# A change to a kernel

A Trainium2 kernel in Tile for eight cores. Each change is traced through the code before it is run; then its result is given, and at the end why.

## The inputs

From the reference program:

~~~python
D_MODEL = 1024
BATCH = 1
SEQ = 256
DEPTH = 2
N_A_LAYERS = DEPTH // 2
N_B_LAYERS = DEPTH - N_A_LAYERS
RMS_EPS = 1e-6
GATED_NORM_EPS = 1e-5
SSM_EXPAND = 2
SSM_D_INNER = SSM_EXPAND * D_MODEL
SSM_HEAD_DIM = 64
SSM_N_HEADS = SSM_D_INNER // SSM_HEAD_DIM
SSM_N_GROUPS = 8
SSM_D_STATE = 128
SSM_CONV = 4
SSM_CHUNK = 128
SSM_CONV_DIM = SSM_D_INNER + 2 * SSM_N_GROUPS * SSM_D_STATE
SSM_IN_DIM = SSM_D_INNER + SSM_CONV_DIM + SSM_N_HEADS
ATT_PATTERNS = ((128, 1), (512, 4), (2048, 16))
ATT_N_GROUPS = len(ATT_PATTERNS)
ATT_HEAD_DIM = 128
ATT_HEADS_PER_GROUP = 8
ATT_KV_HEADS_PER_GROUP = 2
ATT_Q_DIM = ATT_N_GROUPS * ATT_HEADS_PER_GROUP * ATT_HEAD_DIM
ATT_KV_DIM = ATT_N_GROUPS * ATT_KV_HEADS_PER_GROUP * ATT_HEAD_DIM
ATT_OUT_DIM = ATT_HEADS_PER_GROUP * ATT_HEAD_DIM
ROPE_DIM = ATT_HEAD_DIM // 4
ROPE_THETA = 500000.0
FFN_DIM = 2816
FFN_CONV = 3
kernel_name = 'yoco_mamba2_dilated_attn_hybrid'
~~~

The reference program's inputs, by name, type and shape, before any split over the cores:

~~~text
x: bfloat16 [1, 256, 1024]
a_norm: bfloat16 [1, 1024]
ssm_w_in: bfloat16 [1, 1024, 6176]
ssm_conv_w: bfloat16 [1, 4, 4096]
ssm_conv_b: bfloat16 [1, 4096]
ssm_dt_bias: bfloat16 [1, 32]
ssm_a_log: bfloat16 [1, 32]
ssm_d: bfloat16 [1, 32]
ssm_norm: bfloat16 [1, 2048]
ssm_w_out: bfloat16 [1, 2048, 1024]
kv_norm: bfloat16 [1024]
w_kv: bfloat16 [1024, 1536]
b_norm: bfloat16 [1, 1024]
att_w_q: bfloat16 [1, 1024, 3072]
att_w_o: bfloat16 [1, 1024, 1024]
ffn_norm: bfloat16 [2, 1024]
ffn_w_up: bfloat16 [2, 1024, 5632]
ffn_conv_w: bfloat16 [2, 3, 5632]
ffn_w_down: bfloat16 [2, 2816, 1024]
final_norm: bfloat16 [1024]
~~~

## The kernel

This version passes the check below.

~~~python
import numpy as np
import ml_dtypes
import concourse.bass as bass
import concourse.tile as tile
from concourse import mybir
BF = mybir.dt.bfloat16
F32 = mybir.dt.float32
F16 = mybir.dt.float16
U16 = mybir.dt.uint16
AF = mybir.ActivationFunctionType
ALU = mybir.AluOpType
ENG = mybir.EngineType
GRP = [list(range(8))]
S8 = ("core_a", "core_b", "hbm")
LNEXP = "natural_log_exp_and_others"
D = 1024
T = 256
FF = 2816
FC = 352
NEG = -1.0e30
SCALE = 128.0 ** -0.5
NJ = (128, 128, 96)
def input_shard_spec():
    return {
        "ssm_norm": (None, S8),
        "ssm_dt_bias": (None, S8),
        "ssm_a_log": (None, S8),
        "ssm_d": (None, S8),
        "ssm_w_out": (None, None, S8),
        "att_w_o": (None, None, S8),
        "ffn_w_down": (None, None, S8),
        "final_norm": (S8,),
    }
def _consts():
    p = np.arange(128)[:, None]
    f = np.arange(128)[None, :]
    neg = lambda ok: np.where(ok, 0.0, NEG)
    causal = f <= p
    upper = f >= p
    m4 = (p - f) % 4 == 0
    m16 = (p - f) % 16 == 0
    early = np.concatenate([(p == f), (p <= f), (p > f), neg(upper)], axis=1).astype(ml_dtypes.bfloat16)
    rt = np.zeros((128, 128))
    for i in range(16):
        rt[i + 16, i] = -1.0
        rt[i, i + 16] = 1.0
    late = np.concatenate(
        [neg(causal), neg(causal & m4), neg(causal & m16), neg(upper), neg(upper & m4), neg(upper & m16),
         neg(upper), neg(m4), neg(m16), neg(causal), neg(m4), neg(m16), rt],
        1,
    ).astype(ml_dtypes.bfloat16)
    inv = np.power(np.float32(500000.0), -np.arange(0, 32, 2, dtype=np.float32) / 32)
    ang = np.arange(T, dtype=np.float32)[None, :] * inv[:, None]
    cos = np.ones((32, T), np.float32)
    sin = np.zeros((32, T), np.float32)
    cos[0:16] = np.cos(ang)
    cos[16:32] = np.cos(ang)
    sin[0:16] = np.sin(ang)
    sin[16:32] = np.sin(ang)
    trig = np.concatenate([cos, sin], 1)
    flat = np.concatenate([np.ones((32, T)), np.zeros((32, T))], 1)
    trigs = np.stack([trig] * 6 + [flat] * 2 + [trig * SCALE]).astype(np.float16)
    sel = np.zeros((8, 128, 256), np.float32)
    for c in range(8):
        sel[c, :, (c // 4) * 128 : (c // 4) * 128 + 128] = np.eye(128)
    return early, late, trigs, sel.astype(np.float16)
def kernel(tc, ins, outs):
    from contextlib import ExitStack
    nc = tc.nc
    with ExitStack() as es:
        P = es.enter_context(tc.sbuf_pool(name="main", bufs=1))
        PS = es.enter_context(tc.psum_pool(name="ps", bufs=1))
        es.enter_context(tc.manual_schedule(engines={ENG.PE, ENG.Activation, ENG.DVE, ENG.Pool, ENG.SP}))
        _body(tc, nc, P, PS, ins, outs[0])
def _body(tc, nc, P, PS, ins, out):
    V, A, G, PE, SP = nc.vector, nc.scalar, nc.gpsimd, nc.tensor, nc.sync
    def sb(name, shape, dt=BF, **kw):
        return P.tile(shape, dt, name=name, **kw)
    def bank(name, shape, dt=F32, tag="mm"):
        return PS.tile(shape, dt, name=name, tag=tag, bufs={"mm": 4, "cv": 2, "sm": 2}[tag])
    def mm(o, l, r, s, e):
        PE.matmul(o, l, r, start=s, stop=e, skip_group_check=True)
    early_np, late_np, trig_np, sel_np = _consts()
    early_d = nc.inline_tensor(early_np, name="c_early")
    late_d = nc.inline_tensor(late_np, name="c_late")
    trig_d = nc.inline_tensor(trig_np, name="c_trig")
    sel_d = nc.inline_tensor(sel_np, name="c_sel")
    x_in = ins["x"]
    w_in = ins["ssm_w_in"]
    yall = [sb(f"yall{h}", [128, 8, 2, 128], F16) for h in range(2)]
    xal = {n: [sb(f"xal{n}{h}", [128, 8, 128], F16) for h in range(2)] for n in "abc"}
    hal = {i: [[sb(f"ha{i}{h}{j}", [NJ[j], 8, 128], F16) for j in range(3)] for h in range(2)] for i in range(2)}
    kval = [sb(f"kval{h}", [128, 8, 192], F16) for h in range(2)]
    oal = [sb(f"oal{h}", [128, 8, 128], F16) for h in range(2)]
    pal = [sb(f"pal{h}", [128, 8, 130], U16) for h in range(2)]
    recv = yall + [t for n in "abc" for t in xal[n]] + [t for i in range(2) for h in range(2) for t in hal[i][h]]
    recv += kval + oal + pal
    xt = sb("xt", [128, 2, D], tag="big0")
    ce = sb("ce", [128, 4, 128])
    A.dma_start(out=ce[:], in_=early_d[:].rearrange("p (a b) -> p a b", b=128))
    def load_x(t):
        SP.dma_start(out=xt[:, t, :], in_=x_in[0, t * 128 : t * 128 + 128, :])
    load_x(0)
    rowa = sb("rowa", [8, 128])
    G.dma_start(out=rowa[:], in_=ins["a_norm"][0, :].rearrange("(a b) -> a b", b=128))
    A.preload_act_table_set(LNEXP)
    pid = SP.partition_id()
    pidg = G.partition_id()
    def wcols(name, col, n, k=8):
        t = sb(name, [128, k, n], tag=name)
        SP.dma_start(
            out=t[:], in_=w_in[0, :, bass.ds(col, n)].rearrange("(k p) c -> p k c", p=128)
        )
        return t
    rows4 = sb("rows4", [4, 512])
    rown = sb("rown", [2, 128])
    brow = sb("brow", [1, 4, 128])
    h12 = sb("h12", [128, 3, 4])
    cw = ins["ssm_conv_w"][0].rearrange("t (s c) -> t s c", s=4)
    cbias = ins["ssm_conv_b"]
    for i, n in enumerate(("ssm_dt_bias", "ssm_a_log")):
        G.dma_start(out=h12[:, i, :], in_=ins[n][0:1, :].broadcast_to([128, 4]))
    G.dma_start(out=rows4[:, 256:512].rearrange("t (s c) -> t s c", s=2), in_=cw[:, 2:4, bass.ds(pidg * 128, 128)])
    G.dma_start(
        out=brow[:, 2:4, :],
        in_=cbias[0:1, :].rearrange("o (s c) -> o s c", s=4)[:, 2:4, bass.ds(pidg * 128, 128)],
    )
    G.dma_start(out=rows4[:, 0:256], in_=ins["ssm_conv_w"][0, :, bass.ds(pidg * 256, 256)])
    G.dma_start(out=brow[:, 0:2, :], in_=cbias[0:1, bass.ds(pidg * 256, 256)].rearrange("o (j c) -> o j c", c=128))
    G.dma_start(out=rown[:], in_=ins["ssm_norm"][0, :].rearrange("(j c) -> j c", c=128))
    G.dma_start(out=h12[:, 2, :], in_=ins["ssm_d"][0:1, :].broadcast_to([128, 4]))
    wB = wcols("wB", pid * 128 + 4096, 128)
    wdt = wcols("wdt", pid * 4 + 6144, 4)
    load_x(1)
    wC = wcols("wC", pid * 128 + 5120, 128)
    wxs = wcols("wxs", pid * 256 + 2048, 256)
    wz = wcols("wz", pid * 256, 256)
    rowb = sb("rowb", [32, 128])
    rowc = sb("rowc", [12, FC])
    SP.dma_start(
        out=rowc[:],
        in_=ins["ffn_conv_w"].rearrange("l t (g f) -> (l t g) f", g=2)[:, bass.ds(pid * FC, FC)],
    )
    for i, n in enumerate(("kv_norm", "b_norm")):
        src = ins[n][:] if n == "kv_norm" else ins[n][0, :]
        SP.dma_start(out=rowb[8 * i : 8 * i + 8, :], in_=src.rearrange("(a b) -> a b", b=128))
    SP.dma_start(out=rowb[16:32, :], in_=ins["ffn_norm"][:, :].rearrange("l (a b) -> (l a) b", b=128))
    xo = sb("xo", [128, 2, 128])
    SP.dma_start(
        out=xo[:], in_=x_in[0, :, bass.ds(pid * 128, 128)].rearrange("(t p) c -> p t c", p=128)
    )
    w_out = sb("w_out", [128, 16, 128])
    SP.dma_start(out=w_out[:], in_=ins["ssm_w_out"][0].rearrange("(k p) c -> p k c", p=128))
    wup = [sb(f"wup{i}", [128, 8, 2, FC]) for i in range(2)]
    wd = [sb("wd0", [128, 8, 2, 128]), None]
    wd2 = [sb("wd20", [96, 8, 128]), None]
    def gate(dst, src):
        V.tensor_copy(dst, src)
    def load_up(i, g, src=None):
        if src is not None:
            gate(wup[i][0:1, 0, g, 0:1], src)
        SP.dma_start(
            out=wup[i][:, :, g, :],
            in_=ins["ffn_w_up"][i, :, bass.ds(pid * FC + g * FF, FC)].rearrange("(k p) c -> p k c", p=128),
        )
    def load_down(i, src=None):
        dsrc = ins["ffn_w_down"][i].rearrange("(r q) c -> r q c", q=FC)
        if src is not None:
            gate(wd[i][0:1, 0, 0, 0:1], src)
            gate(wd2[i][0:1, 0, 0:1], src)
        SP.dma_start(
            out=wd[i][:], in_=dsrc[:, 0:256].rearrange("r (q two) c -> q r two c", two=2)
        )
        SP.dma_start(out=wd2[i][:], in_=dsrc[:, 256:FC].rearrange("r q c -> q r c"))
    load_up(0, 0)
    load_up(0, 1)
    ident, tri, stri, uneg = ce[:, 0, :], ce[:, 1, :], ce[:, 2, :], ce[:, 3, :]
    onesD = sb("onesD", [128, 128])
    V.memset(onesD[:], 1.0 / D)
    ones = sb("ones", [128, T])
    V.memset(ones[:], 1.0)
    u = sb("u", [128, 4, 3 + T], F16)
    V.memset(u[:, :, 0:3], 0.0)
    uf = [sb(f"uf{j}", [NJ[j], 2, 2 + T], F16) for j in range(3)]
    for j in range(3):
        V.memset(uf[j][:, :, 0:2], 0.0)
    identh = sb("identh", [128, 128], F16)
    V.tensor_copy(identh[:], ident)
    identf = sb("identf", [128, 128], F32)
    cc = None
    def warm(n):
        w = bank(f"warm{warm.i}", [128, 512], tag="cv")
        warm.i += 1
        for _ in range(n):
            mm(
                w[:].rearrange("p (a b) -> p a b", a=2), onesD[:], ones[:, None, :].broadcast_to([128, 2, T]), True, True
            )
    warm.i = 0
    eps6 = sb("eps6", [128, 1], F32)
    eps5 = sb("eps5", [128, 1], F32)
    V.memset(eps6[:], 1e-6)
    V.memset(eps5[:], 1e-5)
    lns = [sb(f"lns{i}", [128, 129], F32) for i in range(2)]
    def rsq(dst, src, eps, scale=1.0):
        lns.reverse()
        l = lns[0][:, 0 : src.shape[1]]
        A.activation(l, src, AF.Ln, bias=eps[:], scale=scale)
        A.activation(dst, l, AF.Exp, scale=-0.5)
    ssq = sb("ssq", [128, 2], F32)
    r0 = sb("r0", [128, 2], F32)
    junks = sb("junks", [128, 2, D], tag="big2")
    xT = sb("xT", [128, 8, T], F16, tag="xT")
    dgf = sb("dgf", [128, 2, 128], F16)
    rr = sb("rr", [128, T], F32)
    vt = sb("vt", [128, 16], F32)
    dg = sb("dg", [128, 4, 4, 128], tag="wF")
    tps = {}
    pj = {}
    cvp = {}
    H = [slice(0, 128), slice(128, 256)]
    def xsq(t):
        A.activation(junks[:, t, :], xt[:, t, :], AF.Square, scale=1.0 / 32, accum_out=ssq[:, t : t + 1])
    def xtrans(t):
        tps[t] = [bank(f"xtp{t}{b}", [128, 4, 128], BF) for b in range(2)]
        for k in range(8):
            PE.transpose(tps[t][k // 4][:, k % 4, :], xt[:, t, k * 128 : k * 128 + 128], ident)
    def xevac(t, nv):
        for k in range(nv):
            V.tensor_scalar(xT[:, k, H[t]], tps[t][k // 4][:, k % 4, :], an[:, k : k + 1], None, ALU.mult)
        for k in range(nv, 8):
            A.activation(xT[:, k, H[t]], tps[t][k // 4][:, k % 4, :], AF.Copy, scale=an[:, k : k + 1])
    def xnorm(t):
        rsq(r0[:, t : t + 1], ssq[:, t : t + 1], eps6)
        A.activation(dgf[:, t, :], ident, AF.Copy, scale=r0[:, t : t + 1])
    def rrow(t):
        rr_ps = bank(f"rr_ps{t}", [128, 128], tag="sm")
        mm(rr_ps[:], ones[:, 0:128], dgf[:, t, :], True, True)
        A.activation(rr[:, H[t]], rr_ps[:], AF.Copy)
    def taps(i0):
        vt_ps = bank(f"vt_ps{i0}", [128, 8], BF, tag="cv")
        for i in range(2):
            PE.transpose(
                vt_ps[:, i * 4 : i * 4 + 4], rows4[:, (i0 + i) * 128 : (i0 + i) * 128 + 128], ident[0:4, 0:4]
            )
        V.tensor_copy(vt[:, i0 * 4 : i0 * 4 + 8], vt_ps[:])
    def mk_dg(eng, i):
        for t in range(4):
            eng.tensor_scalar(dg[:, i, t, :], ident, vt[:, 4 * i + t : 4 * i + t + 1], None, ALU.mult)
    def proj(p, c, parts=(0, 1)):
        if 0 in parts:
            pj[p, c] = bank(f"pj{p}{c}", [128, 2, 128])
        for i in parts:
            w = [wxs[:, :, 0:128], wxs[:, :, 128:256], wB[:], wC[:], wz[:, :, 0:128], wz[:, :, 128:256]][2 * p + i]
            for k in range(8):
                mm(pj[p, c][:, i, :], w[:, k, :], xT[:, k, H[c]], k == 0, k == 7)
    def evac_u(p, c):
        dst = u[:, 2 * p : 2 * p + 2, 3 + c * 128 : 131 + c * 128] if p < 2 else zr[:, :, H[c]]
        V.tensor_tensor(dst, pj[p, c][:], rr[:, None, H[c]].broadcast_to([128, 2, 128]), ALU.mult)
    def conv(p, c):
        cvp[p, c] = ps = bank(f"cv{p}{c}", [128, 2, 128], tag="cv")
        for i in range(2):
            for t in range(4):
                mm(ps[:, i, :], dg[:, 2 * p + i, t, :], u[:, 2 * p + i, c * 128 + t : c * 128 + t + 128], t == 0, False)
            mm(ps[:, i, :], brow[:, 2 * p + i, :], ones[0:1, 0:128], False, True)
    sgt = {}
    def sig(*pcs):
        src = {}
        for pc in pcs:
            src[pc] = cvp[pc][:] if pc[0] < 2 else zr[:, :, H[pc[1]]]
            sgt[pc] = sb(f"sgm{pc[0]}{pc[1]}", [128, 2, 128], F32, tag="th", bufs=2)
        for pc in pcs:
            A.activation(sgt[pc][:], src[pc], AF.Relu, bias=c40[:])
        for pc in pcs:
            A.activation(sgt[pc][:], sgt[pc][:], AF.Exp, scale=-1.0, bias=c40[:])
        for pc in pcs:
            A.activation(sgt[pc][:], sgt[pc][:], AF.Ln, bias=1.0)
        for pc in pcs:
            A.activation(sgt[pc][:], sgt[pc][:], AF.Exp, scale=-1.0)
    def silu_out(p, c):
        src = cvp[p, c][:] if p < 2 else zr[:, :, H[c]]
        dst = act[:, 2 * p : 2 * p + 2, H[c]] if p < 2 else zs[:, :, H[c]]
        V.scalar_tensor_tensor(dst, sgt[p, c][:], 2.0, src, ALU.mult, ALU.mult)
    act = sb("act", [128, 4, T], F16)
    zs = sb("zs", [128, 2, T], F16)
    zr = sb("zr", [128, 2, T], F32, tag="zr")
    c40 = sb("c40", [128, 1], F32)
    V.memset(c40[:], 40.0)
    z4 = sb("z4", [128, 2, 4], F32)
    nab = sb("nab", [128, 2, 4], F32)
    e4 = sb("e4", [128, 2, 4], F32)
    l4 = sb("l4", [128, 2, 4], F32)
    ea = sb("ea", [128, 4], F32)
    dt = sb("dt", [128, 2, 4], F32)
    adt = sb("adt", [128, 2, 4], F16)
    nadt = sb("nadt", [128, 2, 4], F16)
    dt32 = sb("dt32", [128, 2, 4], F32)
    def dt_mm():
        dt_ps = bank("dt_ps", [128, 2, 4], tag="sm")
        for t in range(2):
            for k in range(8):
                mm(dt_ps[:, t, :], xT[:, k, H[t]], wdt[:, k, :], k == 0, k == 7)
        for t in range(2):
            V.scalar_tensor_tensor(z4[:, t, :], dt_ps[:, t, :], r0[:, t : t + 1], h12[:, 0, :], ALU.mult, ALU.add)
        V.scalar_tensor_tensor(nab[:], z4[:], -1.0, z4[:], ALU.mult, ALU.min)
        A.activation(e4[:], nab[:], AF.Exp)
        A.activation(ea[:], h12[:, 1, :], AF.Exp)
        A.activation(l4[:], e4[:], AF.Ln, bias=1.0)
    def dt_chain():
        V.scalar_tensor_tensor(dt[:], z4[:], 0.0, l4[:], ALU.max, ALU.add)
        V.scalar_tensor_tensor(
            adt[:], dt[:], -1.0, ea[:, None, :].broadcast_to([128, 2, 4]), ALU.mult, ALU.mult
        )
        V.tensor_scalar(nadt[:], adt[:], -1.0, None, ALU.mult)
        V.tensor_scalar(dt32[:], dt[:], 32.0, None, ALU.mult)
    wkv = sb("wkv", [128, 8, 192], tag="big1")
    wq = sb("wq", [128, 8, 3, 128], tag="big2")
    rt = sb("rt", [128, 128])
    sel = sb("sel", [128, 2, 128], F16)
    SP.dma_start(
        out=wkv[:, :, 0:128], in_=ins["w_kv"][:, bass.ds(pid * 128, 128)].rearrange("(k p) c -> p k c", p=128)
    )
    SP.dma_start(
        out=wkv[:, :, 128:192], in_=ins["w_kv"][:, bass.ds(pid * 64 + 1024, 64)].rearrange("(k p) c -> p k c", p=128)
    )
    def load_q(q, src=None):
        if src is not None:
            gate(wq[0:1, 0, q, 0:1], src)
        SP.dma_start(
            out=wq[:, :, q, :],
            in_=ins["att_w_q"][0, :, bass.ds(pid * 128 + q * 1024, 128)].rearrange("(k p) c -> p k c", p=128),
        )
    SP.dma_start(out=rt[:], in_=late_d[:, 1536:1664])
    SP.dma_start(out=sel[:], in_=sel_d[bass.ds(pid, 1)].rearrange("o p (a b) -> (o p) a b", b=128))
    warm(6)
    an_ps = bank("an_ps", [128, 8], BF, tag="sm")
    PE.transpose(an_ps[:], rowa[:], ident[0:8, 0:8])
    an = sb("an", [128, 8], F32)
    V.tensor_copy(an[:], an_ps[:])
    xsq(0)
    xtrans(0)
    xevac(0, 5)
    taps(2)
    warm(2)
    xnorm(0)
    mk_dg(V, 2)
    mk_dg(V, 3)
    proj(1, 0, (0,))
    rrow(0)
    xsq(1)
    xtrans(1)
    xevac(1, 5)
    xnorm(1)
    taps(0)
    mk_dg(G, 1)
    dt_mm()
    proj(1, 0, (1,))
    evac_u(1, 0)
    rrow(1)
    dD = sb("dD", [128, 2, 128])
    dcol = sb("dcol", [128, 2], F32)
    dk = sb("dk", [128, 2, 4, 128], F16, tag="wK")
    dd = sb("dd", [128, 4], F32)
    ebc = sb("ebc", [128, 4, 128], F16)
    dtd = sb("dtd", [128, 4], F32)
    def seg(c, full):
        sg = bank(f"sg{c}{full}", [128, 4, 128], tag="sm")
        if full:
            fl = sg[:].rearrange("p h s -> p (h s)")
            mm(fl, tri, nadt[:, c, :, None].broadcast_to([128, 4, 128]), True, False)
            mm(fl, ident, uneg[:, None, :].broadcast_to([128, 4, 128]), False, False)
        for h in range(4):
            mm(sg[:, h, :], adt[:, c, h : h + 1].broadcast_to([128, 128]), tri, not full, True)
        return sg
    xd = sb("xd", [128, 2, 256], F16)
    xds = sb("xds", [128, 256], F16)
    Bt = sb("Bt", [128, 128], F16)
    M = sb("M", [128, 2, 4, 128], F16, tag="wM")
    cbm = sb("cbm", [128, 2, 128], F16)
    st = sb("st", [128, 256], F16)
    CE = sb("CE", [128, 4, 128], F16)
    yg = sb("yg", [128, 2, T], F32, tag="wY")
    ysq = sb("ysq", [128, 2, T])
    yr = sb("yr", [128, T], F32)
    wn = sb("wn", [128, 2], F32)
    ysend = sb("ysend", [128, 2, 2, 128], F16)
    h4 = lambda ap: ap.rearrange("p (h q) -> p h q", q=64)
    dgu = [[sb(f"dgu{i}{j}", [NJ[j], 2, 3, NJ[j]]) for j in range(3)] for i in range(2)]
    vb = sb("vb", [128, 32], F32)
    vbh = sb("vbh", [128, 32])
    vf = sb("vf", [128, 3, 12], F32)
    def mk_dgu(eng, i, j, gs=(0, 1)):
        n = NJ[j]
        for g in gs:
            for t in range(3):
                c = vf[:n, j, (i * 3 + t) * 2 + g : (i * 3 + t) * 2 + g + 1]
                if eng is A:
                    A.activation(dgu[i][j][:, g, t, :], ident[:n, :n], AF.Copy, scale=c)
                else:
                    eng.tensor_scalar(dgu[i][j][:, g, t, :], ident[:n, :n], c, None, ALU.mult)
    def xpose(c):
        xp = bank(f"xp{c}", [128, 256], F16, tag="mm")
        for j in range(2):
            PE.transpose(xp[:, j * 128 : j * 128 + 128], act[:, j, c * 128 : c * 128 + 128], identh[:])
        xds_ops.append(xp)
    def xpose_mul(c):
        V.tensor_tensor(
            h4(xd[:, c, :]), h4(xds_ops[c][:]), dt32[:, c, :, None].broadcast_to([128, 4, 64]), ALU.mult
        )
    xds_ops = []
    def xds_out():
        if True:
            xp = xds_ops[0]
            V.tensor_tensor(h4(xds[:]), h4(xp[:]), dtd[:, :, None].broadcast_to([128, 4, 64]), ALU.mult)
    def small_cols():
        vb_ps = bank("vb_ps", [128, 32], BF, tag="sm")
        PE.transpose(vb_ps[:], rowb[:], ident[0:32, 0:32])
        vf_ps = bank("vf_ps", [128, 3, 12], BF, tag="sm")
        for j in range(3):
            n = NJ[j]
            src = rowc[:, j : j + 255 : 2] if j < 2 else rowc[:, 256:352]
            PE.transpose(vf_ps[:n, j, :], src, ident[0:12, 0:12])
        V.tensor_copy(vb[:], vb_ps[:])
        V.tensor_copy(vf[:, 0:2], vf_ps[:, 0:2])
        V.tensor_copy(vf[:96, 2], vf_ps[:96, 2])
        wn_ps = bank("wn_ps", [128, 2], BF, tag="sm")
        PE.transpose(wn_ps[:], rown[:], ident[0:2, 0:2])
        V.tensor_scalar(wn[:], wn_ps[:], 0.5, None, ALU.mult)
    def gmat(c):
        gp = bank(f"gp{c}", [128, 128], tag="cv")
        mm(gp[:], act[:, 2, H[c]], act[:, 3, H[c]], True, True)
        A.activation(cbm[:, c, :], gp[:], AF.Copy, scale=1.0 / 256)
    def mmul(c):
        V.tensor_tensor(M[:, c], dk[:, c], cbm[:, c, None, :].broadcast_to([128, 4, 128]), ALU.mult)
    conv(1, 0)
    dt_chain()
    cs_ps = bank("cs_ps", [128, 4], tag="sm")
    mm(cs_ps[:], stri, adt[:, 0, :], True, True)
    sg0 = seg(0, True)
    sig((1, 0))
    mk_dg(V, 0)
    for hh in range(2):
        V.tensor_scalar(
            dcol[hh * 64 : hh * 64 + 64, :],
            h12[hh * 64 : hh * 64 + 64, 2, :].rearrange("p (j h) -> p j h", h=2)[:, :, hh], 0.5, None, ALU.mult,
        )
    for j in range(2):
        G.tensor_scalar(dD[:, j, :], ident, dcol[:, j : j + 1], None, ALU.mult)
    proj(0, 0)
    evac_u(0, 0)
    A.activation(dd[:], cs_ps[:], AF.Exp)
    A.activation(dk[:, 0], sg0[:], AF.Exp)
    silu_out(1, 0)
    conv(0, 0)
    gmat(0)
    proj(1, 1)
    sig((0, 0))
    mmul(0)
    V.tensor_tensor(dtd[:], dt[:, 0, :], dd[:], ALU.mult)
    evac_u(1, 1)
    proj(2, 0)
    evac_u(2, 0)
    silu_out(0, 0)
    sig((2, 0))
    xpose(0)
    xpose_mul(0)
    small_cols()
    conv(1, 1)
    proj(0, 1)
    evac_u(0, 1)
    silu_out(2, 0)
    mk_dgu(G, 0, 0)
    clt = sb("clt", [128, 2048], tag="wxs")
    cl = clt[:, 0:1536].rearrange("p (a b) -> p a b", b=128)
    trigk = clt[:, 1536:2048].bitcast(F16).rearrange("p (a b) -> p a b", b=T)
    SP.dma_start(out=trigk[0:32], in_=trig_d[bass.ds(pid, 1)].rearrange("o p (a b) -> (o p) a b", b=T))
    trigq = sb("trigq", [128, 2, T], F16, tag="wC")
    SP.dma_start(out=trigq[0:32], in_=trig_d[8].rearrange("p (a b) -> p a b", b=T))
    for tr, v0 in ((trigq, SCALE), (trigk, 1.0)):
        for q0, qn in ((32, 32), (64, 64)):
            G.memset(tr[q0 : q0 + qn, 0, :], v0)
            G.memset(tr[q0 : q0 + qn, 1, :], 0.0)
    yp = {}
    def ymm(c):
        yp[c] = bank(f"yp{c}", [128, 2, 128])
        for j in range(2):
            mm(yp[c][:, j, :], dD[:, j, :], act[:, j, c * 128 : c * 128 + 128], True, False)
            for hh in range(2):
                h = 2 * j + hh
                o = yp[c][hh * 64 : hh * 64 + 64, j, :]
                mm(o, xd[:, c, h * 64 : h * 64 + 64], M[:, c, h, :], False, c == 0)
                if c == 1:
                    mm(o, st[:, h * 64 : h * 64 + 64], CE[:, h, :], False, True)
    def ygate(c):
        s = slice(c * 128, c * 128 + 128)
        V.tensor_tensor(yg[:, :, s], yp[c][:], zs[:, :, s], ALU.mult)
        V.tensor_tensor(ysq[:, :, s], yg[:, :, s], yg[:, :, s], ALU.mult)
        ys_ps = bank(f"ys{c}", [128, 128], tag="sm")
        for j in range(2):
            mm(ys_ps[:], onesD[:], ysq[:, j, s], j == 0, j == 1)
        return ys_ps
    ygw = sb("ygw", [128, 2, 2, 128], F32)
    def yout(c, ys_ps, mid=lambda: None):
        s = slice(c * 128, c * 128 + 128)
        for j in range(2):
            V.tensor_scalar(ygw[:, c, j, :], yg[:, j, s], wn[:, j : j + 1], None, ALU.mult)
        rsq(yr[:, s], ys_ps[:], eps5)
        mid()
        V.tensor_tensor(ysend[:, c], ygw[:, c], yr[:, None, s].broadcast_to([128, 2, 128]), ALU.mult)
    def scale_kv(ks):
        for k in ks:
            V.tensor_scalar(wkv[:, k].bitcast(F16), wkv[:, k], vb[:, k : k + 1], None, ALU.mult)
    def scale_q(ks, part):
        for k in ks:
            w = wq[:, k, 0:2] if part == 0 else wq[:, k, 2]
            A.activation(w.bitcast(F16), w, AF.Copy, scale=vb[:, 8 + k : 9 + k])
    sems = {}
    def send(key, dst, src, pat):
        sem = cc.sems[len(sems)]
        sems[key] = sem
        inc = cc.remote_dma_broadcast_einops(dst, src, remote_sem=sem, repeat=pat)
        cc.wait_inc(sem, inc, acquire=[dst])
    def scale_rows(w, base, ks=range(8), extra=1.0):
        for k in ks:
            if extra == 1.0:
                V.tensor_scalar(w[:, k].bitcast(F16), w[:, k], vb[:, base + k : base + k + 1], None, ALU.mult)
            else:
                V.tensor_scalar(w[:, k].bitcast(F16), w[:, k], vb[:, base + k : base + k + 1], extra, ALU.mult, ALU.mult)
    NS = 26
    coll = tc.collective(replica_groups=GRP, shared_outs=[t[:] for t in recv], sems=NS)
    cc = coll.__enter__()
    ymm(0)
    ys0 = ygate(0)
    conv(0, 1)
    sig((1, 1), (0, 1))
    sg1 = seg(1, True)
    proj(2, 1)
    xds_out()
    yout(0, ys0, lambda: evac_u(2, 1))
    send("y0", yall[0][:], ysend[:, 0], "R p j t -> S p R j t")
    silu_out(1, 1)
    silu_out(0, 1)
    bp = bank("bp", [128, 128], F16, tag="cv")
    PE.transpose(bp[:], act[:, 2, 0:128], identh[:])
    gmat(1)
    A.activation(Bt[:], bp[:], AF.Copy)
    xpose(1)
    sge = seg(1, False)
    A.activation(dk[:, 1], sg1[:], AF.Exp)
    A.activation(ebc[:], sge[:], AF.Exp)
    xpose_mul(1)
    mmul(1)
    st_ps = bank("st_ps", [128, 256], tag="cv")
    mm(st_ps[:], Bt[:], xds[:], True, True)
    A.activation(st[:], st_ps[:], AF.Copy, scale=0.125)
    sig((2, 1))
    V.tensor_tensor(CE[:], ebc[:], act[:, 3, None, 128:256].broadcast_to([128, 4, 128]), ALU.mult)
    silu_out(2, 1)
    load_q(0, ysend[0:1, 0, 0, 0:1])
    load_q(1, ysend[0:1, 0, 0, 0:1])
    def scale_up1(i, k, eng):
        w = wup[i][:, k, 1, :]
        c = vb[:, 16 + 8 * i + k : 17 + 8 * i + k]
        if eng is A:
            A.activation(w.bitcast(F16), w, AF.Copy, scale=c)
        else:
            eng.tensor_scalar(w.bitcast(F16), w, c, None, ALU.mult)
    for k in range(4, 8):
        scale_up1(0, k, A)
    mk_dgu(G, 0, 1, (0,))
    ymm(1)
    xo_ps = bank("xo_ps", [128, T], BF, tag="sm")
    for t in range(2):
        PE.transpose(xo_ps[:, t * 128 : t * 128 + 128], xo[:, t, :], ident)
    ys1 = ygate(1)
    scale_rows(wup[0][:, :, 0, :], 16, range(0, 3))
    yout(1, ys1, lambda: scale_rows(wup[0][:, :, 0, :], 16, range(3, 6)))
    send("y1", yall[1][:], ysend[:, 1], "R p j t -> S p R j t")
    scale_rows(wup[0][:, :, 0, :], 16, range(6, 8))
    for k in range(4):
        scale_up1(0, k, V)
    scale_kv(range(0, 3))
    res = [sb(f"res0{h}", [128, 128], F32) for h in range(2)]
    for h in range(2):
        A.activation(res[h][:], xo_ps[:, h * 128 : h * 128 + 128], AF.Copy)
    mk_dgu(A, 0, 1, (1,))
    mk_dgu(A, 0, 2)
    wo = sb("wo", [128, 8, 128], tag="wz")
    fnw = sb("fnw", [128, 128])
    def resid(h, ps, res, tag, sc=1.0):
        xs = sb(f"xs_{tag}{h}", [128, 128], F16)
        V.scalar_tensor_tensor(xs[:], ps[:], sc, res[h][:], ALU.mult, ALU.add)
        send(f"x{tag}{h}", xal[tag][h][:], xs[:], "R p t -> S p R t")
        new = sb(f"res_{tag}{h}", [128, 128], F32)
        V.scalar_tensor_tensor(new[:], ps[:], sc, res[h][:], ALU.mult, ALU.add)
        res[h] = new
        return xs
    def outproj(h):
        op = bank(f"op{h}", [128, 128])
        for k in range(16):
            mm(op[:], w_out[:, k, :], yall[h][:, k // 2, k % 2, :], k == 0, k == 15)
        return resid(h, op, res, "a")
    def squares(x, tag):
        sq = sb(f"sq_{tag}", [128, 8, 128], tag="sq", bufs=2)
        A.activation(sq[:, 0:3], x[:, 0:3], AF.Square)
        V.tensor_tensor(sq[:, 3:8], x[:, 3:8], x[:, 3:8], ALU.mult)
        return sq
    def row_rms(sq, tag):
        ss = bank(f"ss_{tag}", [128, 128], tag="sm")
        for k in range(8):
            mm(ss[:], onesD[:], sq[:, k, :], k == 0, k == 7)
        r = sb(f"r_{tag}", [128, 128], F32)
        rsq(r[:], ss[:], eps6)
        return r
    srt = sb("srt", [128, 9, 128], F32, tag="wF")
    class Ffn:
        def __init__(self, i, h, x):
            self.i, self.h, self.x = i, h, x
            self.t = f"f{i}{h}"
            self.ps, self.g = {}, {}
            self.w = wup[i].bitcast(F16)
        def sq(self):
            self.s = squares(self.x, self.t)
        def rms(self):
            self.r = row_rms(self.s, self.t)
        def up(self, j):
            n = NJ[j]
            self.ps[j] = ps = bank(f"up{self.t}{j}", [128, 2, 128])
            for g in range(2):
                for k in range(8):
                    mm(ps[:n, g], self.w[:, k, g, j : j + 255 : 2] if j < 2 else self.w[:, k, g, 256:FC], self.x[:, k, :], k == 0, k == 7)
        def evac(self, j):
            n = NJ[j]
            o = 2 + self.h * 128
            V.tensor_tensor(
                uf[j][:, :, o : o + 128], self.ps[j][:n], self.r[:n, None, :].broadcast_to([n, 2, 128]), ALU.mult
            )
        def cv(self, j):
            n = NJ[j]
            o = self.h * 128
            cp = bank(f"fc{self.t}{j}", [128, 2, 128], tag="cv")
            for g in range(2):
                for t in range(3):
                    mm(cp[:n, g], dgu[self.i][j][:, g, t, :], uf[j][:, g, o + t : o + t + 128], t == 0, t == 2)
            ix = (3 * self.h + j) % 3
            r = srt[:n, ix, :]
            gc = srt[:n, 6 + ix, :]
            gv = srt[:n, 3 + ix, :]
            V.tensor_scalar(gc, cp[:n, 0], -40.0, None, ALU.max)
            A.activation(r, gc, AF.Exp, scale=-1.0)
            A.activation(r, r, AF.Ln, bias=1.0)
            A.activation(r, r, AF.Exp, scale=-1.0)
            V.scalar_tensor_tensor(gv, cp[:n, 1], 1.0 / 16, gc, ALU.mult, ALU.mult)
            self.g[j] = (gv, r)
        def fin(self, j):
            gv, r = self.g[j]
            hs = sb(f"hs{self.t}{j}", [NJ[j], 128], F16)
            V.tensor_tensor(hs[:], gv, r, ALU.mult)
            send(f"h{self.t}{j}", hal[self.i][self.h][j][:], hs[:], "R p t -> S p R t")
            return hs
    def ffn_pair(i, a, x, slot=lambda n, g=None: None):
        b = Ffn(i, 1, x[1])
        a.up(0)
        a.rms()
        a.up(1)
        a.evac(0)
        a.up(2)
        a.evac(1)
        slot(0)
        b.sq()
        a.evac(2)
        a.cv(0)
        b.up(0)
        a.cv(1)
        a.fin(0)
        b.rms()
        a.cv(2)
        a.fin(1)
        slot(1)
        b.up(1)
        b.evac(0)
        h = a.fin(2)
        slot(2, h)
        b.up(2)
        b.evac(1)
        b.cv(0)
        b.evac(2)
        b.cv(1)
        b.fin(0)
        b.cv(2)
        b.fin(1)
        b.fin(2)
    def down(i, h):
        dn = bank(f"dn{i}{h}", [128, 128])
        n = 0
        for j in range(3):
            for r in range(8):
                w = wd[i][:, r, j, :] if j < 2 else wd2[i][:, r, :]
                mm(dn[:], w, hal[i][h][j][:, r, :], n == 0, n == 23)
                n += 1
        return dn
    xs0 = outproj(0)
    load_q(2, xs0[0:1, 0:1])
    scale_kv(range(3, 8))
    scale_q(range(0, 3), 0)
    fa = Ffn(0, 0, xal["a"][0])
    fa.sq()
    warm(4)
    xs1 = outproj(1)
    scale_q(range(3, 7), 0)
    load_down(0, xs1[0:1, 0:1])
    gate(cl[0:1, 0, 0:1], xs1[0:1, 0:1])
    SP.dma_start(out=cl, in_=late_d[:, 0:1536].rearrange("p (a b) -> p a b", b=128))
    mk_dgu(G, 1, 0)
    mk_dgu(G, 1, 1, (0,))
    def slot0(n, g=None):
        if n == 0:
            scale_q((7,), 0)
        if n == 2:
            gate(wo[0:1, 0, 0:1], g[0:1, 0:1])
            SP.dma_start(out=wo[:], in_=ins["att_w_o"][0].rearrange("(k p) c -> p k c", p=128))
    ffn_pair(0, fa, xal["a"], slot0)
    for h in range(2):
        dn = down(0, h)
        xs = resid(h, dn, res, "b", 16.0)
    load_up(1, 0, xs[0:1, 0:1])
    scale_q(range(8), 1)
    mk_dgu(G, 1, 1, (1,))
    mk_dgu(G, 1, 2, (0,))
    k_own = sb("k_own", [128, 2, 192], F16)
    kT = sb("kT", [128, 2, 3, 128], F16, tag="wM")
    qT = sb("qT", [128, 2, 3, 128], F16, tag="wK")
    v = sb("v", [128, 2, 384], F16, tag="wY")
    xb = xal["b"]
    rk = {}
    st_ = {}
    def att_kv(h, sq):
        kp = bank(f"kp{h}", [128, 128])
        vp = bank(f"vp{h}", [128, 64])
        for k in range(8):
            mm(kp[:], wkv[:, k, 0:128].bitcast(F16), xb[h][:, k, :], k == 0, k == 7)
        for k in range(8):
            mm(vp[:], xb[h][:, k, :], wkv[:, k, 128:192].bitcast(F16), k == 0, k == 7)
        ss = bank(f"ss_at{h}", [128, 129], tag="sm")
        for k in range(8):
            mm(ss[:, 0:128], onesD[:], sq[:, k, :], k == 0, k == 7)
        for k in range(8):
            mm(ss[:, 128:129], sq[:, k, :], onesD[:, 0:1], k == 0, k == 7)
        r = sb(f"r_at{h}", [128, 129], F32)
        rsq(r[:], ss[:], eps6)
        rk[h] = (kp, vp, r)
    def att_kv2(h):
        kp, vp, r = rk[h]
        s = slice(h * 128, h * 128 + 128)
        rck = sb(f"rck{h}", [128, 2, 128], F32)
        V.tensor_tensor(rck[:], trigk[:, :, s], r[:, None, 0:128].broadcast_to([128, 2, 128]), ALU.mult)
        tk = sb(f"tk{h}", [128, 2, 128], F16)
        V.tensor_tensor(tk[:], kp[:, None, :].broadcast_to([128, 2, 128]), rck[:], ALU.mult)
        A.activation(k_own[:, h, 128:192], vp[:], AF.Copy, scale=r[:, 128:129])
        rk[h] = (tk, r)
    def att_kv3(h):
        tk, r = rk[h]
        ro = bank(f"rok{h}", [128, 128], tag="cv")
        mm(ro[:], ident, tk[:, 0, :], True, False)
        mm(ro[:], rt, tk[:, 1, :], False, True)
        A.activation(k_own[:, h, 0:128], ro[:], AF.Copy)
        send(f"k{h}", kval[h][:], k_own[:, h, :], "R p t -> S p R t")
    def att_q(h, gs):
        s = slice(h * 128, h * 128 + 128)
        n = len(gs)
        qp = bank(f"qp{h}{n}", [128, n, 128])
        for i, g in enumerate(gs):
            for k in range(8):
                mm(qp[:, i, :], wq[:, k, g, :].bitcast(F16), xb[h][:, k, :], k == 0, k == 7)
        if h not in st_:
            st_[h] = sb(f"tq{h}", [128, 2, 3, 128], F16)
        for i in range(2):
            V.tensor_tensor(
                st_[h][:, i, gs[0] : gs[0] + n], qp[:], trigq[:, i, None, s].broadcast_to([128, n, 128]), ALU.mult
            )
    def att_q2(h):
        tq = st_[h]
        ro = bank(f"roq{h}", [128, 3, 128], tag="cv")
        mm(ro[:], ident, tq[:, 0], True, False)
        mm(ro[:], rt, tq[:, 1], False, True)
        V.tensor_tensor(qT[:, h], ro[:], rk[h][1][:, None, 0:128].broadcast_to([128, 3, 128]), ALU.mult)
    def att_sel(h):
        kh = kval[h][:, 0:6, 0:128].rearrange("p (g s) t -> p g s t", s=2)
        vh = kval[h][:, :, 128:192].rearrange("p (g s f) d -> p g s f d", g=2, s=2)
        kp = bank(f"ks{h}", [128, 3, 128], tag="sm")
        for s in range(2):
            mm(kp[:], sel[:, s, :], kh[:, :, s, :], s == 0, s == 1)
        A.activation(kT[:, h], kp[:], AF.Copy)
        vp = bank(f"vs{h}", [128, 3, 128], tag="sm")
        for s in range(2):
            mm(vp[:, 0, :], kval[h][:, 6 + s, 0:128], sel[:, s, :], s == 0, s == 1)
        for g in range(2):
            for s in range(2):
                mm(vp[:, 1 + g, :], sel[:, s, :], vh[:, g, s], s == 0, s == 1)
        A.activation(v[:, h, :], vp[:].rearrange("p g d -> p (g d)"), AF.Copy)
    def flat(ap):
        return ap.rearrange("p g s -> p (g s)")
    X = mybir.AxisListType.X
    mx = sb("mx", [128, 4], F32)
    pT = [sb(f"pT{i}", [128, 3, 128], F16) for i in range(3)]
    dgm = sb("dgm", [128, 2, 128])
    def mask_diag(ps, tr):
        mm(flat(ps[:]), ident, flat(cl[:, 3:6, :] if tr else cl[:, 0:3, :]), True, False)
    def mask_off(ps, tr):
        mm(flat(ps[:]), ident, flat(cl[:, 9:12, :] if tr else cl[:, 6:9, :]), True, False)
    def scores(name, hq, hk, tr, tag):
        ps = bank(name, [128, 3, 128], tag=tag)
        (mask_diag if hq == hk else mask_off)(ps, tr)
        for g in range(3):
            a, b = qT[:, hq, g, :], kT[:, hk, g, :]
            mm(ps[:, g, :], b if tr else a, a if tr else b, False, True)
        return ps
    def scale_up0(ks, eng):
        for k in ks:
            w = wup[1][:, k, 0, :]
            if eng is A:
                A.activation(w.bitcast(F16), w, AF.Copy, scale=vb[:, 24 + k : 25 + k])
            else:
                V.tensor_scalar(w.bitcast(F16), w, vb[:, 24 + k : 25 + k], None, ALU.mult)
    def maxdiag(h, cols, ncol):
        m = mx[:, cols : cols + 1]
        if ncol == 2:
            V.tensor_tensor(m, m, mx[:, cols + 1 : cols + 2], ALU.max)
        V.tensor_scalar(dgm[:, h, :], ident, m, -1.0, ALU.mult, ALU.mult)
    def sub_exp(ps, h, dst):
        mm(flat(ps[:]), ones[:, 0:128], dgm[:, h, None, :].broadcast_to([128, 3, 128]), False, True)
        A.activation(dst[:], ps[:], AF.Exp)
    def av(h, parts):
        ov = bank(f"ov{h}", [128, 2, 128])
        n = len(parts) * 3
        for which in (1, 0):
            i = 0
            for hk, p in parts:
                for g in range(3):
                    l = v[:, hk, g * 128 : g * 128 + 128] if which == 0 else ones[:, 0:128]
                    mm(ov[:, which, :], l, p[:, g, :], i == 0, i == n - 1)
                    i += 1
            if which == 1:
                ld = sb(f"ld{h}", [128, 128], F32)
                rd = sb(f"rd{h}", [128, 128], F32)
                A.activation(ld[:], ov[:, 1, :], AF.Ln)
                A.activation(rd[:], ld[:], AF.Exp, scale=-1.0)
        os_ = sb(f"osend{h}", [128, 128], F16)
        V.tensor_tensor(os_[:], ov[:, 0, :], rd[:], ALU.mult)
        send(f"o{h}", oal[h][:], os_[:], "R p t -> S p R t")
        return os_
    sqs = [squares(xb[h], f"at{h}") for h in range(2)]
    att_kv(0, sqs[0])
    att_kv2(0)
    att_kv(1, sqs[1])
    att_kv2(1)
    att_kv3(0)
    att_q(0, (0, 1))
    att_kv3(1)
    load_up(1, 1, k_own[0:1, 1, 0:1])
    mk_dgu(G, 1, 2, (1,))
    for k in range(5):
        scale_up1(1, k, G)
    scale_up0(range(0, 3), A)
    att_q(1, (0, 1))
    att_q(0, (2,))
    att_q2(0)
    att_q(1, (2,))
    att_q2(1)
    att_sel(0)
    scale_up0(range(3, 6), V)
    s00 = scores("s00", 0, 0, False, "mm")
    t00 = scores("t00", 0, 0, True, "cv")
    V.tensor_reduce(mx[:, 0:1], flat(s00[:]), X, ALU.max)
    maxdiag(0, 0, 1)
    att_sel(1)
    s10 = scores("s10", 1, 0, False, "mm")
    s11 = scores("s11", 1, 1, False, "mm")
    scale_up0(range(6, 8), V)
    sub_exp(t00, 0, pT[0])
    V.tensor_reduce(mx[:, 1:2], flat(s10[:]), X, ALU.max)
    V.tensor_reduce(mx[:, 2:3], flat(s11[:]), X, ALU.max)
    maxdiag(1, 1, 2)
    t10 = scores("t10", 1, 0, True, "cv")
    t11 = scores("t11", 1, 1, True, "sm")
    os0 = av(0, [(0, pT[0])])
    sub_exp(t10, 1, pT[1])
    sub_exp(t11, 1, pT[2])
    os1 = av(1, [(0, pT[1]), (1, pT[2])])
    for k in range(5, 8):
        scale_up1(1, k, V)
    warm(0)
    for h in range(2):
        ao = bank(f"ao{h}", [128, 128])
        for k in range(8):
            mm(ao[:], wo[:, k, :], oal[h][:, k, :], k == 0, k == 7)
        xs = resid(h, ao, res, "c")
    wd[1] = sb("wd1", [128, 8, 2, 128], tag="big0")
    wd2[1] = sb("wd21", [96, 8, 128], tag="wB")
    load_down(1, xs[0:1, 0:1])
    SP.dma_start(out=fnw[:], in_=ins["final_norm"][None, :].broadcast_to([128, 128]))
    V.tensor_copy(identf[:], ident)
    rt_ps = bank("rt_ps", [128, 2, 128], tag="sm")
    fc = Ffn(1, 0, xal["c"][0])
    fc.sq()
    ffn_pair(1, fc, xal["c"])
    for t in range(2):
        PE.transpose(rt_ps[:, t, :], res[t][:], identf[:])
    rtk = sb("rtk", [128, 2, 128], F32)
    V.tensor_copy(rtk[:], rt_ps[:])
    xf = sb("xf", [128, 2, 128], F32)
    pay = sb("pay", [128, 2, 130], U16)
    junk = sb("junk", [128, 128])
    fr = sb("fr", [128, 2], F32)
    fss = sb("fss", [128, 2], F32)
    ob = sb("ob", [128, 2, 8, 128], tag="xT")
    def fin(t):
        fp = bank(f"fin{t}", [128, 128])
        n = 0
        for j in range(3):
            for r_ in range(8):
                w = wd[1][:, r_, j, :] if j < 2 else wd2[1][:, r_, :]
                mm(fp[:], hal[1][t][j][:, r_, :], w, n == 0, n == 23)
                n += 1
        V.scalar_tensor_tensor(xf[:, t, :], fp[:], 16.0, rtk[:, t, :], ALU.mult, ALU.add)
        A.activation(junk[:], xf[:, t, :], AF.Square, scale=1.0 / 32, accum_out=pay[:, t, 128:130].bitcast(F32))
        V.tensor_tensor(pay[:, t, 0:128].bitcast(BF), xf[:, t, :], fnw[:], ALU.mult)
        send(f"p{t}", pal[t][:], pay[:, t, :], "R p t -> S p R t")
    def emit(t):
        V.tensor_reduce(fss[:, t : t + 1], pal[t][:, :, 128:130].bitcast(F32).rearrange("p r t -> p t r"), X, ALU.add)
        rsq(fr[:, t : t + 1], fss[:, t : t + 1], eps6)
        V.tensor_scalar(ob[:, t, 0:5], pal[t][:, 0:5, 0:128].bitcast(BF), fr[:, t : t + 1], None, ALU.mult)
        A.activation(ob[:, t, 5:8], pal[t][:, 5:8, 0:128].bitcast(BF), AF.Copy, scale=fr[:, t : t + 1])
        rows_ = out[0, t * 128 : t * 128 + 128, :]
        SP.dma_start(out=rows_[:, 0:640], in_=ob[:, t, 0:5].rearrange("p r c -> p (r c)"))
        (A if t else SP).dma_start(out=rows_[:, 640:1024], in_=ob[:, t, 5:8].rearrange("p r c -> p (r c)"))
    fin(0)
    fin(1)
    coll.__exit__(None, None, None)
    emit(0)
    emit(1)
~~~

## The check

Each version is built for the chip and then run in the instruction-level simulator with its race detector on. The run must end, and the outputs must be finite and agree with the reference within bounds. A version can fail by a data race, a semaphore race, a deadlock, NaN or inf, wrong values, a read of memory that it has not written, or a refusal by the build. The simulator fills memory that was never written with NaN and refuses most reads of bytes that still belong to an earlier tile. Tile gives a tile its slot at its first write; tiles of one tag take their slots in the order in which the code first writes them, while other ready work may be reordered; a deadlock over slots is found when the kernel is built. The race detector takes semaphore waits and drains, with what follows from them, as order. Queue order serves between TensorE's matmuls and transposes, except in the row-tile case below; on another engine it does not order a compute instruction's write after an earlier compute instruction's read, whatever the distance. It also counts as data races, when nothing orders them, two engines on one PSUM bank and 32-partition quadrant, reads included; two matmuls from different row tiles of one tiling mode into one bank and quadrant; and two Pool instructions in which different Q7 cores both read or both write the same 16 partitions, the cores being counted from each operand's start partition. A wait on an engine's compute instruction covers its earlier compute instructions. Most reads of SBUF or PSUM bytes last written under another tensor's name are refused, padding included.

## Change 1, to the kernel above

~~~diff
--- before.py
+++ after.py
@@ -106,6 +106,7 @@
     A.preload_act_table_set(LNEXP)
     pid = SP.partition_id()
     pidg = G.partition_id()
+    pida = A.partition_id()
     def wcols(name, col, n, k=8):
         t = sb(name, [128, k, n], tag=name)
         SP.dma_start(
@@ -120,10 +121,10 @@
     cbias = ins["ssm_conv_b"]
     for i, n in enumerate(("ssm_dt_bias", "ssm_a_log")):
         G.dma_start(out=h12[:, i, :], in_=ins[n][0:1, :].broadcast_to([128, 4]))
-    G.dma_start(out=rows4[:, 256:512].rearrange("t (s c) -> t s c", s=2), in_=cw[:, 2:4, bass.ds(pidg * 128, 128)])
-    G.dma_start(
+    A.dma_start(out=rows4[:, 256:512].rearrange("t (s c) -> t s c", s=2), in_=cw[:, 2:4, bass.ds(pida * 128, 128)])
+    A.dma_start(
         out=brow[:, 2:4, :],
-        in_=cbias[0:1, :].rearrange("o (s c) -> o s c", s=4)[:, 2:4, bass.ds(pidg * 128, 128)],
+        in_=cbias[0:1, :].rearrange("o (s c) -> o s c", s=4)[:, 2:4, bass.ds(pida * 128, 128)],
     )
     G.dma_start(out=rows4[:, 0:256], in_=ins["ssm_conv_w"][0, :, bass.ds(pidg * 256, 256)])
     G.dma_start(out=brow[:, 0:2, :], in_=cbias[0:1, bass.ds(pidg * 256, 256)].rearrange("o (j c) -> o j c", c=128))
@@ -338,20 +339,19 @@
     V.tensor_copy(an[:], an_ps[:])
     xsq(0)
     xtrans(0)
-    xevac(0, 5)
+    xevac(0, 4)
+    warm(3)
+    xnorm(0)
+    proj(1, 0, (0,))
+    warm(1)
+    xtrans(1)
     taps(2)
-    warm(2)
-    xnorm(0)
     mk_dg(V, 2)
     mk_dg(V, 3)
-    proj(1, 0, (0,))
     rrow(0)
     xsq(1)
-    xtrans(1)
-    xevac(1, 5)
+    xevac(1, 4)
     xnorm(1)
-    taps(0)
-    mk_dg(G, 1)
     dt_mm()
     proj(1, 0, (1,))
     evac_u(1, 0)
@@ -432,12 +432,26 @@
     def mmul(c):
         V.tensor_tensor(M[:, c], dk[:, c], cbm[:, c, None, :].broadcast_to([128, 4, 128]), ALU.mult)
     conv(1, 0)
+    taps(0)
+    mk_dg(G, 1)
+    sig((1, 0))
     dt_chain()
+    mk_dg(V, 0)
+    proj(0, 0)
+    evac_u(0, 0)
     cs_ps = bank("cs_ps", [128, 4], tag="sm")
     mm(cs_ps[:], stri, adt[:, 0, :], True, True)
     sg0 = seg(0, True)
-    sig((1, 0))
-    mk_dg(V, 0)
+    silu_out(1, 0)
+    A.activation(dd[:], cs_ps[:], AF.Exp)
+    A.activation(dk[:, 0], sg0[:], AF.Exp)
+    conv(0, 0)
+    gmat(0)
+    sig((0, 0))
+    proj(2, 0)
+    mmul(0)
+    evac_u(2, 0)
+    V.tensor_tensor(dtd[:], dt[:, 0, :], dd[:], ALU.mult)
     for hh in range(2):
         V.tensor_scalar(
             dcol[hh * 64 : hh * 64 + 64, :],
@@ -445,30 +459,13 @@
         )
     for j in range(2):
         G.tensor_scalar(dD[:, j, :], ident, dcol[:, j : j + 1], None, ALU.mult)
-    proj(0, 0)
-    evac_u(0, 0)
-    A.activation(dd[:], cs_ps[:], AF.Exp)
-    A.activation(dk[:, 0], sg0[:], AF.Exp)
-    silu_out(1, 0)
-    conv(0, 0)
-    gmat(0)
-    proj(1, 1)
-    sig((0, 0))
-    mmul(0)
-    V.tensor_tensor(dtd[:], dt[:, 0, :], dd[:], ALU.mult)
-    evac_u(1, 1)
-    proj(2, 0)
-    evac_u(2, 0)
     silu_out(0, 0)
     sig((2, 0))
     xpose(0)
     xpose_mul(0)
-    small_cols()
-    conv(1, 1)
-    proj(0, 1)
-    evac_u(0, 1)
+    proj(1, 1)
+    evac_u(1, 1)
     silu_out(2, 0)
-    mk_dgu(G, 0, 0)
     clt = sb("clt", [128, 2048], tag="wxs")
     cl = clt[:, 0:1536].rearrange("p (a b) -> p a b", b=128)
     trigk = clt[:, 1536:2048].bitcast(F16).rearrange("p (a b) -> p a b", b=T)
@@ -529,28 +526,34 @@
     coll = tc.collective(replica_groups=GRP, shared_outs=[t[:] for t in recv], sems=NS)
     cc = coll.__enter__()
     ymm(0)
+    proj(0, 1)
+    conv(1, 1)
     ys0 = ygate(0)
+    evac_u(0, 1)
+    sig((1, 1))
+    small_cols()
+    mk_dgu(G, 0, 0)
+    xds_out()
+    yout(0, ys0, lambda: silu_out(1, 1))
+    send("y0", yall[0][:], ysend[:, 0], "R p j t -> S p R j t")
     conv(0, 1)
-    sig((1, 1), (0, 1))
+    bp = bank("bp", [128, 128], F16, tag="sm")
+    PE.transpose(bp[:], act[:, 2, 0:128], identh[:])
+    sig((0, 1))
+    A.activation(Bt[:], bp[:], AF.Copy)
     sg1 = seg(1, True)
     proj(2, 1)
-    xds_out()
-    yout(0, ys0, lambda: evac_u(2, 1))
-    send("y0", yall[0][:], ysend[:, 0], "R p j t -> S p R j t")
-    silu_out(1, 1)
+    evac_u(2, 1)
     silu_out(0, 1)
-    bp = bank("bp", [128, 128], F16, tag="cv")
-    PE.transpose(bp[:], act[:, 2, 0:128], identh[:])
+    A.activation(dk[:, 1], sg1[:], AF.Exp)
     gmat(1)
-    A.activation(Bt[:], bp[:], AF.Copy)
     xpose(1)
     sge = seg(1, False)
-    A.activation(dk[:, 1], sg1[:], AF.Exp)
     A.activation(ebc[:], sge[:], AF.Exp)
-    xpose_mul(1)
-    mmul(1)
     st_ps = bank("st_ps", [128, 256], tag="cv")
     mm(st_ps[:], Bt[:], xds[:], True, True)
+    mmul(1)
+    xpose_mul(1)
     A.activation(st[:], st_ps[:], AF.Copy, scale=0.125)
     sig((2, 1))
     V.tensor_tensor(CE[:], ebc[:], act[:, 3, None, 128:256].broadcast_to([128, 4, 128]), ALU.mult)
~~~

### Trace

1. The diff, hunk by hunk.
- Hunk 1 adds `pida = A.partition_id()`.
- Hunk 2 moves two DMAs, `rows4[:, 256:512]` and `brow[:, 2:4, :]`, from G to A, indexed by `pida`.
- Hunk 3 makes `xevac` split 4/4, adds `warm(3)` and `warm(1)` (tag cv), moves `proj(1, 0, (0,))`, `xtrans(1)` and `taps(2)`, and takes out `taps(0)` and `mk_dg(G, 1)`.
- Hunk 4 puts `taps(0)`, `mk_dg(G, 1)`, `sig((1, 0))`, `proj(0, 0)` and others after `conv(1, 0)`, reordering tags cv, mm, sm and th.
- Hunk 5 moves `proj(1, 1)` later and removes `small_cols`, `conv(1, 1)`, `proj(0, 1)` and `mk_dgu(G, 0, 0)` from before `clt` (tag wxs).
- Hunk 6 re-adds those after the collective opens, moves `bp` to tag sm, and reorders the second chunk.

2. Hunks 1 and 2. ACT may issue plain HWDGE DMAs. Neither DMA casts, and their shapes and slices are unchanged. `rows4` columns 256:512 feed `taps(2)`, and columns 0:256 still come from G and feed `taps(0)`. `brow[:, 2:4]` feeds `conv(1, c)`. Offsets use `pida * 128`, the same value as `pidg * 128`. Every byte keeps one writer before its reader. Closed.

3. `xevac(t, 4)`: V takes k = 0..3 from `tps[t][0]`, and A takes k = 4..7 from `tps[t][1]`. All eight k are written, and each bank now has one reader engine. `an` is written before. Closed.

4. Tag mm (4 slots) in first-write order: xtp00, xtp01, pj10, xtp10, xtp11, pj00, pj20, xp0, pj11, yp0, pj01, pj21, xp1, yp1. Each is checked against the tile four back.
- xtp11 against xtp00, read by `xevac(0, 4)` earlier.
- pj00 against xtp01, and pj20 against pj10, read by `evac_u(1, 0)`.
- xp0 against xtp10, and pj11 against xtp11.
- yp0 against pj00, and pj01 against pj20, read by `evac_u(2, 0)`.
- pj21 against xp0, whose second reader is `xds_out()`, now before `proj(2, 1)`.
- xp1 against pj11, and yp1 against yp0, read in `ygate(0)`.
Every last reader precedes the replacing write in the code.

5. Can pj10 lose its first half, since `proj(1, 0, (1,))` comes much later? Its k == 0 matmul has `start`, and the Trainium skill (PSUM) says this clears bits over the bank, not data. Half 0 is already finished, so its sums stay.

6. Tag cv (2 slots): warm0, warm1, warm2, vt_ps2, cv10, vt_ps0, cv00, gp0, cv11, cv01, gp1, st_ps.
- cv00 replaces vt_ps0, and gp0 replaces cv10, read by `sig((1, 0))` and `silu_out(1, 0)`, both earlier.
- cv11 replaces gp0, read by the `cbm` copy.
- cv01 replaces cv00 after `silu_out(0, 0)`.
- gp1 replaces cv11, whose last reader `silu_out(1, 1)` sits in `yout(0, ...)`, earlier.
- st_ps replaces cv01, read by `silu_out(0, 1)`, earlier.
No future reader appears here.

7. Tag sm (2 slots): an_ps, rr_ps0, dt_ps, rr_ps1, cs_ps, sg0, ys0, vb_ps, vf_ps, wn_ps, bp, sg1, sge, xo_ps, ys1. vf_ps needs the slot of ys0 or of vb_ps. But ys0 is read by `rsq(yr[:, s], ys_ps[:], eps5)` inside `yout(0, ...)`, which stands after `small_cols()`. Is that a cycle?
- If vf_ps is to take the slot of ys0, the vf transposes on PE wait for A's Ln.
- A before that Ln has only `sig((1, 1))`, which needs cv11 (PE, earlier) and a th slot.
- The Ln writes an `lns` tile used only by A, and reads ys0 from PE matmuls already issued.
- V is held at the vf copies, and `ygw` waits there for `wn`, but neither the Ln nor the Exp needs `ygw` or `wn`.
So A goes ahead, ys0 is freed, and PE continues. vb_ps is freed too, since its V copy stands before the vf copies. This is at most a stall, without a cycle.

8. The rest of sm. bp is checked against vf_ps after its copies, and sg1 against wn_ps. sge against bp, which A's `Bt` copy reads before. xo_ps against sg1 and ys1 against sge, both read by Exps. Closed.

9. Tag th (2 slots): sgm10, sgm00, sgm20, sgm11, sgm01, sgm21. sgm20 follows `silu_out(1, 0)`, sgm11 follows `silu_out(0, 0)`, sgm01 follows `silu_out(2, 0)`, and sgm21 follows `silu_out(1, 1)`. Closed.

10. SBUF tag wxs has one slot. `clt` is first written by `SP.dma_start(out=trigk[0:32], ...)`. The last read of `wxs` is `proj(0, 1)`, now placed after `ymm(0)`, later in the code. Does that DMA overwrite weights, or lock up? A release depends on all accessors, so the DMA waits for `proj(0, 1)`; no overwrite follows. Behind it on SP stands the trigq DMA. On G, the trigk memsets wait too, and `mk_dgu(G, 0, 0)` behind them.
- What does PE need to reach `proj(0, 1)`? It needs `ymm(0)`, with dD (G, before the memsets), `xd` and `M` (V), `act`, and a free mm slot (step 4).
- The projection itself reads `xT` and `wxs`, loaded long before.
Nothing in that list comes from SP or G after the stalled instructions. Other ready work may pass a stalled first write on another engine, so PE reaches the projection and releases the slot.

11. One place between them is `coll.__enter__()`. If it held PE until G had drained, the wait would close into a cycle. Its body is not printed. The printed calls show waits through `send` only, and the first send comes after `proj(0, 1)`. No verdict can rest on the unseen part; it stays a risk.

12. trigq, tag wC: the last read of wC is `proj(1, 1)`, before the trigq DMA. `wo` (wz), `srt` (wF), kT (wM), qT (wK) and `wd1` (big0) are first written much later than the moved readers.

13. Data order of moved reads. `conv(0, 0)` needs dg 0 and 1, made by `mk_dg(V, 0)` and `mk_dg(G, 1)` after `taps(0)`. `dt_chain` precedes the seg and cs matmuls. `gmat(0)` follows `silu_out(1, 0)`, and `mmul(0)` follows `dk[:, 0]`. `wn` precedes `ygw`; `vf` precedes `mk_dgu(G, 0, 0)`; `vb` precedes the scale calls. `conv(0, 1)` follows `evac_u(0, 1)`; `xpose(1)` follows `silu_out(0, 1)`; `st_ps` follows `Bt` and `xds`; `CE` follows `ebc`. Each value is written before it is read, with the same formula.

14. Pool: the moved `mk_dg(G, 1)` and `mk_dgu(G, 0, 0)` start at partition 0 on both operands, in SBUF. Between these two each core keeps to its own partitions, so no cross-core clash arises there.

15. Weighing. Arithmetic and operands are unchanged. The two slot waits on code written later (vf_ps on ys0 or vb_ps, and clt on `proj(0, 1)`) are the only weak points, and both close as stalls at most. The riskiest is the `trigk` DMA into the wxs slot, closed by `proj(0, 1)` needing nothing from SP or G behind it. The unseen collective entry leaves a deadlock as the alternative. A pass is forecast.

Verdict before the run: it passes the check (chance of passing: 64 in 100).

### Result

The version passed the check.

## Why change 1 passed

A near version read memory that it had not written, or went out of bounds:

~~~text
concourse.bass_interp.WorkerFailure: Worker process crashed during simulation: 1 (exit code 1), 2 (exit code 1), 3 (exit code 1), 4 (exit code 1), 5 (exit code 1), 6 (exit code 1), 7 (exit code 1), 8 (exit code 1)
Worker 1 raised RuntimeError: Attempt to read data for sbuf tensor vf_377 (id: 115) accessed memory that's uninitialized
(The other workers' errors are in this exception's `raised`, and on stderr.)
~~~

From that version to this one:

~~~diff
--- before.py
+++ after.py
@@ -467,5 +467,4 @@
     evac_u(1, 1)
     silu_out(2, 0)
-    mk_dgu(G, 0, 0)
     clt = sb("clt", [128, 2048], tag="wxs")
     cl = clt[:, 0:1536].rearrange("p (a b) -> p a b", b=128)
@@ -534,4 +533,5 @@
     sig((1, 1))
     small_cols()
+    mk_dgu(G, 0, 0)
     xds_out()
     yout(0, ys0, lambda: silu_out(1, 1))
~~~

The change moves `small_cols()` from before the `clt` block to after `sig((1, 1))`, inside the collective. `small_cols()` is the only writer of `vf`, through `V.tensor_copy(vf[:, 0:2], vf_ps[:, 0:2])` and `V.tensor_copy(vf[:96, 2], vf_ps[:96, 2])`. `mk_dgu` takes its per-partition scalar from `vf[:n, j, ...]`, so it must be written after it.

The near version left `mk_dgu(G, 0, 0)` behind `silu_out(2, 0)`, ahead of `small_cols()`. At that point in the code `vf` has no writer, so a dependency on the later copies cannot exist as a read-after-write. Pool read the unwritten tile, and all eight workers crashed; worker 1 names `vf_377` as "uninitialized". The message names the tensor, not the instruction; the two-hunk difference leaves this call as the reader.

The passing version puts `mk_dgu(G, 0, 0)` directly after `small_cols()`, so Tile sees the copies first and makes Pool wait for them. The other `mk_dgu` calls stand later still. Before the change the pair stood in the same order. The rule comes from the code and the message: a read depends only on writes already traced.

The stall over `wxs`, and any over ys0, also ended, since nothing that frees those slots waits on the stalled instructions.

On a chip. No chip run of this version is shown, and a pass in the simulator leaves that open.

The trace in hindsight. The forecast was right. Step 13 decided it: "`vf` precedes `mk_dgu(G, 0, 0)`" is the order that the near version lacks. Recounted against the code, the mm, cv, sm and th lists of steps 4, 6, 7 and 9 hold.

Step 10 leaned partly on "Other ready work may pass a stalled first write" for the `trigk` DMA, and step 11 on the unprinted body of `coll.__enter__()`; the clean run settles both doubts, with no deadlock. Step 15 ranked the wxs slot as riskiest, while the near run shows the `vf` order as a break one line away.

To carry over. When a helper that fills a small table is moved later, list every call that reads the table, scalar operands included, and check that each one still stands after the helper in the code.
